# A change to a kernel

A Trainium2 kernel in raw Bass. Each change is traced through the code before it is run; then its result is given, and at the end why.

## The inputs

From the reference program:

~~~python
D_MODEL = 1024
BATCH = 1
SEQ = 512
DEPTH = 2
N_HEADS = 16
HEAD_DIM = 64
A_HEADS = 8
B_HEADS = 8
MOBA_BLOCK = 256
MOBA_TOPK = 3
MOBA_Q_CHUNK = 64
IDX_HEADS = 16
IDX_DIM = 64
DSA_TOPK_MAX = 256
DSA_Q_CHUNK = 128
DILATED_PATTERNS = ((128, 1), (512, 4), (2048, 16))
REL_BUCKETS = 32
REL_MAX_DIST = 128
D_FF = 2816
CONV_WIDTH = 3
RMS_EPS = 1e-6
DEPTH_2 = 1
CTX_LEN = 256
GRID_W = 64
BRANCH_WIDTH = 512
N_BRANCH = 3
A_KV_HEADS = 2
WINDOW = 128
B_KV_HEADS = 2
C_HEADS = 4
C_DK = 128
C_DV = 128
CHUNK = 64
BLOCK = 128
CONV_W = 3
ROPE_THETA = 10000.0
AXIS_ROPE_DIM = HEAD_DIM // 2
N_MOD = 6
EPS = 1e-6
NEG_BIG = -1e30
PROJ_SIZES = (A_HEADS * HEAD_DIM, A_KV_HEADS * HEAD_DIM, A_KV_HEADS * HEAD_DIM,
              B_HEADS * HEAD_DIM, B_KV_HEADS * HEAD_DIM, B_KV_HEADS * HEAD_DIM,
              C_HEADS * C_DK, C_HEADS * C_DK, C_HEADS * C_DK, C_HEADS * C_DV, C_HEADS * C_DV,
              N_BRANCH * D_MODEL)
PROJ_WIDTH = sum(PROJ_SIZES)
def setup_inputs(seed=0):
    out = dict(first_inputs(seed))
    for name, value in second_inputs(seed + 1).items():
        if name != "x":
            out[name + "_2"] = value
    return out
def setup_inputs(seed=0):
    import zlib
    import numpy as np
    out = dict(_drawn_inputs(seed))
    spreads = {}
    factors = {'idx_k_norm': 4.696,
     'attn_norm': 2.96,
     'final_norm': 2.809,
     'ctx_2': 4.4,
     'b_mod_2': 2.826,
     'norm_mix_2': 7.284,
     'norm_ffn_2': 9.971,
     'sink_a_2': 8.0,
     'qn_b_2': 8.0,
     'kn_b_2': 8.0,
     'gn_c_2': 8.0,
     'b_dw_2': 23.633}
    for name, (base, spread) in spreads.items():
        noise = np.random.default_rng([zlib.crc32(name.encode()), seed]).standard_normal(out[name].shape)
        drawn = base * np.exp(spread * noise) if base else spread * noise
        out[name] = jnp.asarray(drawn.astype(out[name].dtype))
    for name, factor in factors.items():
        out[name] = (out[name] * factor).astype(out[name].dtype)
    return out
~~~

## The kernel

This version passes the check below. Parts that the changes do not touch are left out, as marked.

~~~python
import math
from contextlib import ExitStack
import numpy as np
import concourse.bass as bass
from concourse import mybir
F = mybir.dt.float32
R = mybir.dt.float32r
U8 = mybir.dt.uint8
ALU = mybir.AluOpType
ACT = mybir.ActivationFunctionType
AX = mybir.AxisListType
S = 512
D = 1024
KD = 8
DFF = 2816
HALF = 11
# ... lines 17 to 38 left out
MERGE = [(2 * p + j, br) for p in range(4) for br in range(3) for j in range(2)]
EARLY = ((0, 4), (4, 5), (5, 6), (6, 7), (7, 12))
N_EARLY = 12
def gate_unit(n):
    m, br = MERGE[n]
# ... lines 44 to 68 left out
    for n, (m, br) in enumerate(MERGE):
# ... lines 70 to 83 left out
    def up(self, step, by=1):
        self.n += by
        self.value[step] = self.n
        return self.sem, by
    def at(self, step):
        return self.sem, 0 if self.counting else self.value[step]
# ... lines 90 to 97 left out
        self.do, self.seen = do, {}
    def wait_ge(self, sem, value):
        if self.seen.get(id(sem), 0) < value:
            self.do.wait_ge(sem, value)
            self.seen[id(sem)] = value
# ... lines 103 to 106 left out
def build_in(nc, t, out, ctx):
# ... lines 108 to 115 left out
    def sb(name, shape, dt=F, at=None):
        n = int(np.prod(shape[1:])) * (1 if dt == U8 else 4)
        n = (n + 63) // 64 * 64
        if at is None:
            off = top[0]
            top[0] += n
        else:
            off = at
        assert off + n <= nc.sbuf_usable_end, (name, off + n)
        return nc.alloc_sbuf_tensor_at(name, list(shape), dt, offset=off)
    psum = ctx.enter_context(nc.psum_tensor("psum", [128, 4096], F))
    ps = [psum[:, i * 1024:i * 1024 + 1024] for i in range(4)]
    bank = [psum[:, i * 512:i * 512 + 512] for i in range(8)]
# ... lines 129 to 136 left out
    XT = sb("XT", [128, KD, S])
    hH = sb("hH", [128, KD, S], R)
    hL = sb("hL", [128, KD, S], R)
    NR, NH = 3, 3
# ... lines 141 to 149 left out
    sq = [sb(f"sq{i}", [128, S]) for i in range(2)]
# ... lines 151 to 155 left out
    ssum = sb("ssum", [128, S])
    mark1 = top[0]
# ... lines 158 to 178 left out
    top[0] = mark1
    gH = sb("gH", [128, HALF, S], R)
    gL = sb("gL", [128, HALF, S], R)
# ... lines 182 to 184 left out
    cbc1 = sb("cbc1", [128, D])
    ctx_at = top[0]
    mjunk = sb("mjunk", [128, D])
    ctxT = sb("ctxT", [128, KD, CTX], at=ctx_at)
    sq_eps = sb("sq_eps", [128, S], at=ctx_at)
    top[0] = ctx_at + 8192
    cbc = [sb("cbc0", [128, D]), cbc1]
# ... lines 192 to 199 stand in the diff
    hcH = sb("hcH", [128, KD, CTX], R, at=hc_at)
    hcL = sb("hcL", [128, KD, CTX], R, at=hc_at + 8192)
    top[0] = mark1
    mixed2 = sb("mixed2", [128, 8, S])
    yc_at = top[0]
    yc = sb("yc", [128, 4, S])
    mark3 = top[0]
# ... lines 207 to 236 left out
    lfH, lfL = sb("lfH", [128, 6, 128], R), sb("lfL", [128, 6, 128], R)
# ... lines 238 to 242 left out
    Z = [in_blocks(ssum[:, :]), in_blocks(hf[1][:, :])]
    scT = in_blocks(hf[0][:, :])
    qa = [in_blocks(sq[i][:, :]) for i in range(2)]
    st8 = [sb(f"st{i}", [128, 3, 128], at=tails[3 + i]) for i in range(3)]
    f6 = sb("f6", [128, 2, 6], at=mark4 + 8192)
    f6r = sb("f6r", [128, 6], at=mark4 + 8192 + 64)
    e4f = E4[:, :, :, :].rearrange("p a b c -> p (a b c)")
# ... lines 250 to 262 stand in the diff
        return XT[:, n, :] if n < 7 else XT[:, 7, :] if n == 11 else hcG[:, n - 7, :]
    def state(d, c):
        n_ = 4 * d + c
# ... lines 266 to 280 left out
    d_rope, d_park, d_back = several("d_rope", 2), signal("d_park"), several("d_back", 4)
    w_hi, w_lo, gemm = signal("w_hi"), signal("w_lo"), signal("gemm")
    ev_a, ev_v = signal("ev_a"), signal("ev_v")
    eps_s, x_s, sq_s, ss_v, ss_p, tot = (signal(x) for x in ("eps_s", "x_s", "sq_s", "ss_v", "ss_p", "tot"))
# ... lines 285 to 296 left out
    cv_a, cv_v, sg_a, sg_p, gh_s, gl_s = (signal(x) for x in ("cv_a", "cv_v", "sg_a", "sg_p", "gh_s", "gl_s"))
# ... lines 298 to 301 left out
    hn_s, hn_mm, hn_ln, hn_rs, hn_x = (signal(x) for x in ("hn_s", "hn_mm", "hn_ln", "hn_rs", "hn_x"))
    t6_mm, t6_c = signal("t6_mm"), signal("t6_c")
    g_k, g_fa, g_fv, g_fe, g_lt, g_lh, g_ll = (signal("g_" + x) for x in ("k", "fa", "fv", "fe", "lt", "lh", "ll"))
    g_kt, g_cu, g_e, g_kd, g_dc, g_E, g_kv, g_st = (
        signal("g_" + x) for x in ("kt", "cu", "e", "kd", "dc", "E", "kv", "st"))
# ... lines 307 to 309 left out
    g_oc, g_ty, g_tz = signal("g_oc"), signal("g_ty"), signal("g_tz")
    y_h, y_lv, y_lp, m_g, m_v, m_p, m_h, m_l, fin_s = (
        signal(x) for x in ("y_h", "y_lv", "y_lp", "m_g", "m_v", "m_p", "m_h", "m_l", "fin_s"))
    units = weight_units()
    at = {u: n for n, u in enumerate(units)}
# ... lines 315 to 321 stand in the diff
            return wHx[apart[n]][:]
        if n in apart and buf is wLb:
            return wLx[apart[n]][:]
        return buf[n % 3][:, :kt * nc_]
# ... lines 326 to 334 left out
    def ac_high(ac, n):
        if n < len(units):
            ac.wait_ge(*d_raw[n % NR].at(n))
# ... lines 338 to 344 stand in the diff
            ve.wait_ge(*w_hi.at(n))
            ve.do.tensor_tensor(flat_of(wLb, n), flat_of(rawb, n), flat_of(wHb, n).bitcast(F),
                                ALU.subtract).then_inc(*w_lo.up(n))
    def pe_steps(pe, n, parts, group):
        H, L, kt = tiles_of(wHb, n), tiles_of(wLb, n), size(n)[0]
        pe.wait_ge(*low_at(n))
        for k in range(kt):
            for high, low, o, ready in parts:
                ready(k)
                pe.do.matmul(o, H[:, k, :], high(k), start=k == 0, stop=False)
                pe.do.matmul(o, H[:, k, :], low(k), start=False, stop=False)
                ins = pe.do.matmul(o, L[:, k, :], high(k), start=False, stop=k == kt - 1)
            if k == kt - 1:
                ins.then_inc(*gemm.up(n))
            if k % group == group - 1:
                yield
    def pe_unit(pe, n, *parts):
        for _ in pe_steps(pe, n, parts, size(n)[0]):
            pass
    def tiles(z):
        return lambda k: z[:, k, :]
    def norm_ready(pe, z, split):
        def ready(k):
            pe.wait_ge(*hl_v.at((z, k, 1) if z == "ffn2" else (z, k)))
        return tiles(split[0]), tiles(split[1]), ready
    def h_part(pe, z, o):
        high, low, ready = norm_ready(pe, z, (hH, hL))
        return high, low, o, ready
    def c_part(pe, o):
        high, low, ready = norm_ready(pe, "ctx", (hcH, hcL))
# ... lines 375 to 380 left out
    def add_square(lane, own, z, k, n):
# ... lines 382 to 384 left out
        lane.do.tensor_tensor(ssum[:, :n], ssum[:, :n], sq[k % 2][:, :n], ALU.add).then_inc(*own.up((z, k)))
    def pe_total(pe, z, n):
        pe.wait_ge(*(ss_v if z == "attn0" else ss_p).at((z, 5)))
        pe.do.matmul(bank[7][:, :n], C("ones"), ssum[:, :n], start=True, stop=False)
        pe.wait_ge(*sq_s.at((z, 6)))
        pe.do.matmul(bank[7][:, :n], C("ones"), sq[0][:, :n], start=False, stop=False)
        pe.wait_ge(*sq_s.at((z, 7)))
        pe.do.matmul(bank[7][:, :n], C("ones"), sq[1][:, :n], start=False, stop=True).then_inc(*tot.up(z))
    def ac_scale(ac, z, n, to=rs):
        ac.wait_ge(*tot.at(z))
        ac.wait_ge(*eps_s.at(0))
        ac.do.activation(to[:, :n], bank[7][:, :n], ACT.Ln, scale=1.0 / D,
# ... lines 397 to 403 stand in the diff
        ac.wait_ge(*ss_p.at((z, k - 2)))
        ac.do.activation(sq[k % 2][:, tokens(t)], xt(k)[:, tokens(t)], ACT.Square).then_inc(*sq_s.up((z, k, t)))
    def po_half_square(po, z, k, t):
        po.wait_ge(*sq_s.at((z, k, t)))
        po.wait_ge(*ss_p.at((z, 5) if k == 6 else (z, 6, t)))
        po.do.tensor_tensor(ssum[:, tokens(t)], ssum[:, tokens(t)], sq[k % 2][:, tokens(t)],
                            ALU.add).then_inc(*ss_p.up((z, k, t)))
    def pe_half_total(pe, z, k, t):
# ... lines 412 to 414 left out
        ins = pe.do.matmul(bank[7][:, tokens(t)], C("ones"), ssum[:, tokens(t)], start=True, stop=k == 7)
        if k == 7:
            ins.then_inc(*tot.up((z, t)))
    def pe_end_total(pe, z):
        pe.wait_ge(*sq_s.at((z, 7, 1)))
        pe.do.matmul(bank[7][:, tokens(1)], C("ones"), sq[1][:, tokens(1)], start=False, stop=True).then_inc(*tot.up((z, 1)))
    def ac_half_scale(ac, z, t):
        ac.wait_ge(*tot.at((z, t)))
        ac.wait_ge(*eps_s.at(0))
        ac.do.activation(rs[:, tokens(t)], bank[7][:, tokens(t)], ACT.Ln, scale=1.0 / D,
# ... lines 425 to 431 stand in the diff
                if t == 0:
                    pe.wait_ge(*low_at(n))
                    pe.wait_ge(*x_s.at((key, m - 3)))
# ... lines 435 to 441 stand in the diff
                for k in range(last + 1):
                    pe_tile(pe, n, part, k, t == 1 and k == last, half_a.up((key, m)) if t == 0 and k == last else None)
                    if (t, m, k) == (1, 6, 5):
                        pe_half_total(pe, z, 7, 0)
                    elif (t, m, k) == (1, 7, 9):
                        pe_half_total(pe, z, 6, 1)
    def ve_half_tile(ve, key, n, m, t, scale):
        ve.wait_ge(*(gemm.at(n) if t else half_a.at((key, m))))
        ve.wait_ge(*x_before(key, m))
        x_ = xt(m)[:, tokens(t)]
        ve.do.scalar_tensor_tensor(x_, bank[tile_banks[m, t]][:, tokens(t)], scale, x_, ALU.mult,
                                   ALU.add).then_inc(*x_s.up((key, m) if t else (key, m, 0)))
# ... lines 454 to 462 left out
    def ve_half_low(ve, k, t):
        ve.wait_ge(*hh_s.at(("ffn2", k, t)))
        ve.do.scalar_tensor_tensor(hL[:, k, tokens(t)], hf[k % 2][:, tokens(t)], shift_f(k),
                                   hH[:, k, tokens(t)].bitcast(F), ALU.add, ALU.subtract).then_inc(*hl_v.up(("ffn2", k, t)))
    def ac_gain(ac, z, k):
        ac.do.activation(hH[:, k, :], xt(k), ACT.Identity, scale=M(z, k, k + 1)).then_inc(*hh_s.up((z, k)))
    def ve_gain(ve, z, k):
        ve.wait_ge(*hh_s.at((z, k)))
        ve.do.scalar_tensor_tensor(hL[:, k, :], xt(k), M(z, k, k + 1), hH[:, k, :].bitcast(F), ALU.mult,
                                   ALU.subtract).then_inc(*hl_v.up((z, k)))
# ... lines 473 to 558 left out
        return next(x for x in fill[layer] if x.kind == kind and x.c == p)
# ... lines 560 to 567 left out
    def layer_order(a):
        if a.layer == 1:
            out_ = [("ticks", 24)]
            per = [(3, 3)] * 28 + [(2, 2)] * 6 + [(0, 0)]
            last = 8 + 32
        else:
            out_ = [("ticks", 80)]
# ... lines 575 to 582 left out
    def follow(a, ticks, steps, index=None, keep=None):
        for what, n in layer_order(a):
# ... lines 585 to 597 left out
    def pe_fill(pe, layer):
# ... lines 599 to 603 left out
        def mixed(half):
            def ready(k):
                pe.wait_ge(*at_low.at((attn[layer].key, 4 * half + k)))
            return lambda k: mixH[:, 4 * half + k, :], lambda k: mixL[:, 4 * half + k, :], ready
        for x in fill[layer]:
# ... lines 609 to 612 left out
            if x.kind == "wo":
                high, low, ready = mixed(x.half)
# ... lines 615 to 823 left out
    def wide_parts(s, u):
        g, _, i = wide_at(s)
# ... lines 826 to 914 left out
    def ac_wide(ac):
        for s in range(wide_n + 2):
# ... lines 917 to 934 left out
            if s >= 2 and (s - 2) % 4 == 3:
                q = s - 2
                g, c, _ = wide_at(q)
# ... lines 938 to 981 left out
        for n, _ in enumerate(steps):
# ... lines 983 to 1125 left out
    def po_masked(po, a):
        steps = [s for s in range(32) if is_masked(a, s)]
# ... lines 1128 to 1159 left out
    def po_squares(po, z, m, n=S):
# ... lines 1161 to 1217 left out
    def pe_ffn(pe, layer):
        up, down, z = f"up{layer}", f"dn{layer}", normed[layer]
# ... lines 1220 to 1223 left out
        for half in range(2):
            for j in range(HALF):
                n = half * HALF + j
                for what, u, b in (("v", n, j % 2), ("g", 22 + n, 2 + j % 2)):
# ... lines 1228 to 1234 left out
                    elif layer == 2:
                        pe.wait_ge(*x_s.at(("wout", 7)))
                    elif what == "v":
                        pe.wait_ge(*at_m.at((attn[layer].key, 31, 1)))
                    else:
                        pe.wait_ge(*x_s.at(((f"wo{layer}", 1), 7)))
# ... lines 1241 to 1243 left out
            def ready(k, half=half):
                pe.wait_ge(*gl_s.at((layer, half, k)))
            for m in range(8):
                if layer == 2 and half == 1 and m >= 6:
                    continue
                if m >= 3:
                    pe.wait_ge(*x_s.at(((down, half), m - 3)))
                elif half == 1:
                    pe.wait_ge(*x_s.at(((down, 0), (6, 7, 5)[m])))
                else:
                    pe.wait_ge(*(x_s.at(("wout", (6, 7, 5)[m])) if layer == 2 else at_low.at((attn[layer].key, 7))))
                steps = pe_steps(pe, at[down, half * 8 + m], [(tiles(gH), tiles(gL), bank[4 + m % 3], ready)], 1)
                if m == 0:
                    first = steps
                if m < 2:
                    for _ in range(HALF - 1):
                        next(steps)
                if layer == 1 and half == 1 and m == 7:
                    for _ in range(HALF - 2):
                        next(steps)
                    pe_end_sums(pe)
                if m:
                    for x in (first, steps) if m == 1 else (steps,):
                        for _ in x:
                            pass
                if layer == 1 and half == 0 and m == 4:
# ... lines 1270 to 1277 stand in the diff
        pe.wait_ge(*ss_p.at(("end1", 5)))
        pe.do.matmul(bank[7], C("ones"), ssum[:], start=True, stop=False)
        pe.wait_ge(*sq_s.at(("end1", 6)))
        pe.do.matmul(bank[7], C("ones"), sq[0][:], start=False, stop=False)
        pe.wait_ge(*x_s.at((("dn1", 1), 5)))
        pe.wait_ge(*sgv.at("eps"))
        pe.do.matmul(bank[6], C("ones"), ssum_g[:], start=True, stop=False)
    def pe_last_sums(pe):
        pe.wait_ge(*sg2.at(7))
        pe.do.matmul(bank[6], C("ones"), hf[0][:], start=False, stop=False)
        pe.wait_ge(*sg2.at("eps"))
# ... lines 1289 to 1297 stand in the diff
                    lambda k: pe.wait_ge(*hl_v.at(("ffn2", k, t))))
        for n, _ in ns:
            pe.wait_ge(*low_at(n))
        for k in range(KD):
            for n, b in ns:
# ... lines 1303 to 1309 stand in the diff
                    pe_tile(pe, n, part(b, 1), k, k == KD - 1)
    def ac_ffn(ac, layer):
        up, down, z = f"up{layer}", f"dn{layer}", normed[layer]
# ... lines 1313 to 1316 left out
        else:
            ac_half_scale(ac, z, 0)
            ac.wait_ge(*x_s.at(("wout", 6)))
            ac_half_square(ac, z, 6, 1)
            for k in range(KD):
                ac_half_high(ac, k, 0)
                if k == 2:
                    ac.wait_ge(*x_s.at(("wout", 7)))
                    ac_half_square(ac, z, 7, 1)
            ac_half_scale(ac, z, 1)
            for k in range(KD):
                ac_half_high(ac, k, 1)
        j0 = (TAPS2 if layer == 2 else TAPS1)[0][1]
        for half in range(2):
            for j in range(HALF):
# ... lines 1332 to 1338 stand in the diff
                        ac.wait_ge(*gemm.at(at[up, u]))
                    m = n - 2 if j >= 2 else (10, 9)[j] if half else None
                    if m is not None:
# ... lines 1342 to 1347 left out
                ac.wait_ge(*cv_v.at((layer, n, "g")))
                if m is not None:
                    ac.wait_ge(*gl_s.at((layer, m // HALF, m % HALF)))
                ac.do.activation(sg[q][:], cg_[q][:], ACT.Silu).then_inc(*sg_a.up((layer, n)))
                ac.wait_ge(*sg_p.at((layer, n)))
                if half == 1:
                    ac.wait_ge(*gemm.at(at[down, 7]))
                ac.do.activation(gH[:, j, :], sg[q][:], ACT.Copy).then_inc(*gh_s.up((layer, n)))
# ... lines 1356 to 1366 left out
            for m in range(8):
                if layer == 2 and half == 1 and m >= 6:
                    ac.wait_ge(*x_s.at(((down, 1), m, 0)))
# ... lines 1370 to 1375 left out
                if half == 1:
# ... lines 1377 to 1393 left out
                    if layer == 0:
                        ac.wait_ge(*gemm.at(at["up0", 43]))
# ... lines 1396 to 1405 left out
    def ve_ffn(ve, layer, scale=None):
        up, down, z = f"up{layer}", f"dn{layer}", normed[layer]
# ... lines 1408 to 1412 left out
        else:
            ve.wait_ge(*m_p.at((7, 2)))
            for t in range(2):
# ... lines 1416 to 1422 left out
                ve_half_low(ve, KD - 1, t)
        for half in range(2):
            for j in range(HALF):
                n = half * HALF + j
                q = j % 2
                for what, u, b, dst in (("v", n, q, cv), ("g", 22 + n, 2 + q, cg_)):
                    d, of_ = dst[q], bank[b]
                    if layer < 2:
                        of_ = scaled[what]
                        ve.wait_ge(*gemm.at(at[up, u]))
# ... lines 1433 to 1439 stand in the diff
                        to, of = (d[:, off:], of_[:, :S - off]) if off > 0 else (d[:, :S + off], of_[:, -off:])
                        if i:
                            ve.wait_ge(*cv_v.at((layer, n, what, 0)))
                        ve.do.scalar_tensor_tensor(to, of, w_, to, ALU.mult, ALU.add).then_inc(
                            *cv_v.up((layer, n, what) if i else (layer, n, what, 0)))
                if layer < 2:
                    ve_mods(ve, layer, mod_units(layer, half, j))
            for m in range(8):
                n = at[down, half * 8 + m]
                if layer == 2 and half == 1 and m >= 6:
                    ve_half_tile(ve, (down, 1), n, m, 0, scale(m))
# ... lines 1451 to 1455 left out
                else:
                    ve.wait_ge(*gemm.at(n))
                    ve.wait_ge(*x_before((down, half), m))
                    ve.do.scalar_tensor_tensor(xt(m), bank[4 + m % 3], scale(m), xt(m), ALU.mult,
                                               ALU.add).then_inc(*x_s.up(((down, half), m)))
                if not (layer == 1 and half == 1 and m == 7):
                    ve_low(ve, n + 3)
                if half == 1 and layer == 1 and 0 < m < 7:
# ... lines 1464 to 1466 left out
                    ve.do.tensor_tensor(ssum_g[:], ssum_g[:], hf[0][:], ALU.add).then_inc(*sgv.up(m))
# ... lines 1468 to 1471 left out
                if half == 1 and layer == 1 and m == 6:
                    ve.wait_ge(*sgv.at(6))
                    ve.wait_ge(*ss_p.at(("end1", 5)))
                    ve.do.scalar_tensor_tensor(ssum_g[:], ssum[:], EPS, ssum_g[:], ALU.mult, ALU.add).then_inc(*sgv.up("sum"))
# ... lines 1476 to 1519 left out
    def sp_ffn(sp, layer):
        up, down = f"up{layer}", f"dn{layer}"
# ... lines 1522 to 1607 left out
    def ac_head_square(ac, key):
        src, _, _, squares, _, _ = head_rows(key)
        ac.do.activation(squares, src, ACT.Square).then_inc(*hn_s.up(key))
    def pe_head_sum(pe, key):
        _, _, _, squares, _, b = head_rows(key)
        pe.wait_ge(*hn_s.at(key))
        pe.do.matmul(b, C("blk"), squares, start=True, stop=True).then_inc(*hn_mm.up(key))
    def ac_head_log(ac, key):
        _, _, _, _, factor, b = head_rows(key)
        ac.wait_ge(*hn_mm.at(key))
        ac.do.activation(factor, b, ACT.Ln, scale=1.0 / 64, bias=eps_t[:, 0:1]).then_inc(*hn_ln.up(key))
# ... lines 1619 to 1621 left out
        ac.do.activation(factor, factor, ACT.Exp, scale=-0.5).then_inc(*hn_rs.up(key))
    def ve_head(ve, key):
        src, _, gain, _, factor, _ = head_rows(key)
# ... lines 1625 to 1627 left out
    def pe_tile(pe, n, part, k, last=False, tell=None):
        high, low, o, ready = part
        H, L, kt = tiles_of(wHb, n), tiles_of(wLb, n), size(n)[0]
# ... lines 1631 to 1646 left out
    def pe_block2(pe):
        ns = [unit2(*x) for x in front2]
# ... lines 1649 to 1657 left out
        for slot in range(KD + 4):
# ... lines 1659 to 1663 left out
        for k, _ in enumerate(pe_steps(pe, unit2("v", 1, 0), [h_part(pe, "mix2", bank[0]), c_part(pe, bank[1][:, :CTX])], 1)):
# ... lines 1665 to 1674 left out
        for k, _ in enumerate(pe_steps(pe, unit2("q", 0, 0), [h_part(pe, "mix2", bank[6])], 1)):
# ... lines 1676 to 1679 left out
        for k, _ in enumerate(pe_steps(pe, unit2("q", 0, 1), [h_part(pe, "mix2", bank[0])], 1)):
# ... lines 1681 to 1684 left out
        for k, _ in enumerate(pe_steps(pe, unit2("q", 0, 2), [h_part(pe, "mix2", bank[2])], 1)):
# ... lines 1686 to 1690 left out
        for k, _ in enumerate(pe_steps(pe, unit2("q", 0, 3), [h_part(pe, "mix2", bank[1])], 1)):
# ... lines 1692 to 1694 left out
    def ac_evict2(ac, kind, g, c):
# ... lines 1696 to 1700 left out
        to = vtmp[g][:, 0:S] if kind == "v" else ktmp[g]
# ... lines 1702 to 1710 left out
        ac.do.activation(qtmp[c], bank[b], ACT.Copy, scale=(-0.125, 1.0)[g]).then_inc(*ev_a.up(n))
# ... lines 1712 to 1747 left out
        ve.do.tensor_tensor(sc1[:, 48:56], gm, M("final"), ALU.mult).then_inc(*bl.up("gmf"))
# ... lines 1749 to 1788 left out
            ve.do.scalar_tensor_tensor(xt(k), xt(k), M("final", k, k + 1), rs[:], ALU.mult,
                                       ALU.mult).then_inc(*x_s.up(("fin1", k)))
    def po_block2(po):
        ffn1_done(po)
        for key in ropes2:
# ... lines 1794 to 1825 left out
    def ac_queries(ac):
        for c in range(4):
            for i in range(4):
                if i == 3:
# ... lines 1830 to 1832 left out
                    ac.wait_ge(*hn_mm.at(query_before(("q", 1, c))))
# ... lines 1834 to 1868 left out
    def g_order():
        out_ = [("ticks", 0, 6), ("fb", 0, 0), ("ticks", 0, 99)]
# ... lines 1871 to 1895 stand in the diff
        f, v, q, b, s = [(at["win", n + h], x) for n, x in ((16, "f"), (24, "v"), (12, "q"), (20, "b"), (28, "s"))]
        return [f, v, b, q, s] if h else [q, f, v, b, s]
# ... lines 1898 to 1906 left out
        return ev_a.at(n if what in "qsg" else (n, "ctx"))
    def pe_heads(pe, h):
# ... lines 1909 to 1911 left out
        for n, what in fill_units(h):
# ... lines 1913 to 1916 left out
            elif what == "f" and h >= 2:
                pe.wait_ge(*hn_ln.at(("t", h - 2)))
# ... lines 1919 to 1930 left out
        for n, what in fill_units(h):
# ... lines 1932 to 1963 left out
        for n, what in fill_units(h):
# ... lines 1965 to 1970 left out
    def ticks(gens, make, lane, h, n):
        if h not in gens:
            gens[h] = make(lane, h)
        for _ in range(n):
# ... lines 1975 to 1979 left out
    def pe_tail(pe, h):
        pe.wait_ge(*hn_s.at(("t", h)))
        pe.wait_ge(*g_cp.at((h, 1, 7)))
        pe.do.matmul(tail_bank(h), C("ones"), sq[0][:], start=True, stop=True).then_inc(*hn_mm.up(("t", h)))
    def ac_tail_square(ac, h):
        ac.wait_ge(*g_o.at(h))
        ac.do.activation(sq[0][:], bank[2], ACT.Square).then_inc(*hn_s.up(("t", h)))
# ... lines 1987 to 1991 left out
    def ac_tail(ac, h):
        ac.wait_ge(*hn_mm.at(("t", h)))
        if h:
            ac.wait_ge(*g_tz.at(h - 1))
        ac.do.activation(rs[:], tail_bank(h), ACT.Ln, scale=1.0 / 128, bias=eps_t[:, 0:1]).then_inc(*hn_ln.up(("t", h)))
        ac.wait_ge(*hn_ln.at(("t", h)))
        ac.do.activation(rs[:], rs[:], ACT.Exp, scale=-0.5).then_inc(*hn_rs.up(("t", h)))
    def ve_tail(ve, h):
        ve.wait_ge(*hn_rs.at(("t", h)))
        if h < 3:
            ve.do.tensor_tensor(rs[:], XT[:, 7, :], rs[:], ALU.mult).then_inc(*g_ty.up(h))
        else:
            ve.do.scalar_tensor_tensor(rs[:], bank[2], M("gn"), rs[:], ALU.mult, ALU.mult).then_inc(*g_ty.up(h))
    def po_tail(po, h):
        po.wait_ge(*g_ty.at(h))
        po.wait_ge(*ev_a.at(at["win", 28 + h]))
        po.do.tensor_tensor(yc[:, h, :], yc[:, h, :], rs[:], ALU.mult).then_inc(*g_tz.up(h))
    def ac_split(ac, c):
        ac.do.activation(yH(c), branch(c), ACT.Copy).then_inc(*y_h.up(c))
    def ve_split(ve, c):
        ve.wait_ge(*y_h.at(c))
        ve.do.tensor_tensor(yL[:, c, :], branch(c), yH(c).bitcast(F), ALU.subtract).then_inc(*y_lv.up(c))
# ... lines 2014 to 2131 left out
    def ac_recurrence(ac, gens):
        g_begin(ac)
        for x in order_g:
            what, h, d = x[0], x[1], x[2] if len(x) > 2 else None
            if what == "ticks":
# ... lines 2137 to 2148 stand in the diff
                    ac_sigmoid(ac, n)
            elif what == "fb":
                ac.wait_ge(*g_fv.at((h, d, 1)))
# ... lines 2152 to 2160 left out
            elif what == "lf":
                ac.wait_ge(*g_lt.at((h, d)))
                ac.do.activation(lfH[:, 0:4, :], b3(bank[4], 4), ACT.Copy).then_inc(*g_lh.up((h, d, 0)))
                ac.do.activation(lfH[:, 4:6, :], b3(bank[5][:, :CTX], 2), ACT.Copy).then_inc(*g_lh.up((h, d, 1)))
# ... lines 2165 to 2173 left out
            elif what == "decay":
                grp = x[3]
                for c in range(4):
                    ac.wait_ge(*g_dc.at((h, d, grp, c)))
# ... lines 2178 to 2208 left out
    def ve_recurrence(ve, gens):
        g_begin(ve)
        scored = None
        for x in order_g:
            what, h, d = x[0], x[1], x[2] if len(x) > 2 else None
            if what == "ticks":
                ticks(gens, ve_heads, ve, h, d)
            elif what == "fb":
                if (h, d) == (0, 0):
# ... lines 2218 to 2224 stand in the diff
                ve.do.tensor_tensor(lfL[:, 0:4, :], b3(bank[4], 4), lfH[:, 0:4, :].bitcast(F),
                                    ALU.subtract).then_inc(*g_ll.up((h, d, 0)))
                ve.wait_ge(*g_lh.at((h, d, 1)))
                ve.do.tensor_tensor(lfL[:, 4:6, :], b3(bank[5][:, :CTX], 2), lfH[:, 4:6, :].bitcast(F),
                                    ALU.subtract).then_inc(*g_ll.up((h, d, 1)))
            elif what == "v6":
# ... lines 2231 to 2237 stand in the diff
            elif what == "kt":
                ve.wait_ge(*g_kt.at((h, d)))
                ve.wait_ge(*g_e.at((h, d, 0)))
# ... lines 2241 to 2244 left out
            elif what == "state":
                first, second = ((4, 5), (5, 4))[d]
                s0 = (0, 3)[d]
                if x[3] == 0:
# ... lines 2249 to 2254 left out
                    ve.do.scalar_tensor_tensor(state(d, s0), state(d, s0), f6[:, d, second:second + 1], b128(3, second - 4),
                                               ALU.mult, ALU.add).then_inc(*g_st.up((h, d, 1)))
                    continue
                for i, c in enumerate(((0, 1, 2), (3, 2, 1))[d]):
                    to = c + (1, -1)[d]
                    ve.wait_ge(*g_st.at((h, d, 1 + i)))
                    ve.do.scalar_tensor_tensor(state(d, to), state(d, c), f6[:, d, c:c + 1], b128(2, c),
                                               ALU.mult, ALU.add).then_inc(*g_st.up((h, d, 2 + i)))
# ... lines 2263 to 2267 left out
            elif what == "qa":
                ve.wait_ge(*g_E.at((h, d, 0, 3)))
                ve.wait_ge(*ev_a.at(at["win", 12 + h]))
                if h:
                    ve.wait_ge(*g_o.at(h - 1))
                    ve.wait_ge(*hn_mm.at(("t", h - 1)))
# ... lines 2274 to 2290 left out
    def po_recurrence(po):
        g_begin(po)
        for x in order_g:
# ... lines 2294 to 2296 left out
            elif what == "zp":
# ... lines 2298 to 2300 left out
                po.do.tensor_tensor(Z[0], in_blocks(kcc[0][:, 0:S]), in_blocks(kcc[1][:, 0:S]), ALU.add).then_inc(*g_zi.up(h))
# ... lines 2302 to 2309 left out
    def sp_recurrence(sp):
        g_begin(sp)
        sp.do.dma_start(e4f, t["decay"].rearrange("p a b -> p (a b)")).then_inc(*d_dec.up(0, 16))
        sp.wait_ge(*bl.at("dec"))
        sp.do.dma_start(lmf, t["lmask"]).then_inc(*d_lm.up(0, 16))
        for n, _ in fill_units(0)[-3:]:
# ... lines 2316 to 2319 left out
    def pe_merge(pe):
        for n, (m, br) in enumerate(MERGE):
            z = n % 2
            def ready(k, br=br):
                pe.wait_ge(*y_lv.at(4 * br + k))
            if n >= N_EARLY:
                pe.wait_ge(*m_g.at(MERGE[n - 2]))
# ... lines 2327 to 2329 left out
            if n >= 2:
                pe.wait_ge(*m_v.at(MERGE[n - 2]))
            else:
# ... lines 2333 to 2353 stand in the diff
                ac.wait_ge(*g_tz.at(3))
                ac_split(ac, 11)
            if n >= N_EARLY:
                ac_high(ac, at[gate_unit(n)] + 3)
# ... lines 2358 to 2370 stand in the diff
            ac.wait_ge(*x_s.at(("wout", m)))
            if m == 0:
                ac.wait_ge(*m_v.at((7, 2)))
            ac_square(ac, "ffn2", m, xt(m))
        for m in (6, 7):
# ... lines 2376 to 2388 stand in the diff
                ve_low(ve, at[gate_unit(n)] + 3)
            ve_low(ve, at["wbr", 8 * br + m] + 3)
# ... lines 2391 to 2407 stand in the diff
            ve.wait_ge(*x_before("wout", m))
            ve.do.scalar_tensor_tensor(xt(m), bank[4 + m % 3], modT[:, 16 + m, 0:1], xt(m), ALU.mult,
                                       ALU.add).then_inc(*x_s.up(("wout", m)))
            ve_low(ve, n + 3)
        ve_wout_half(ve, 6, 0)
# ... lines 2413 to 2436 stand in the diff
            for m in (6, 7):
                po_half_square(po, "ffn2", m, t)
    def sp_merge(sp):
        for n, (m, br) in enumerate(MERGE):
            if n >= N_EARLY:
                sp_raw(sp, at[gate_unit(n)] + 6)
            sp_raw(sp, at["wbr", 8 * br + m] + 6)
            if n >= 10 and n % 2 == 0 and n < 18:
                i = (n - 10) // 2
                sp.wait_ge(*m_v.at(MERGE[2 * i]))
                sp.wait_ge(*m_v.at(MERGE[2 * i + 1 if i < 3 else 11]))
                sp.do.dma_start(XT[:, 2 * i:2 * i + 2, :], t["park"][:, 2 * i:2 * i + 2, :]).then_inc(*d_back[i].up(0, 16))
        sp_units(sp, "wout", 0, 8)
    def shift_f(k):
        return modT[:, 24 + k, 0:1]
    def tensor_program(pe):
        follow(E0, pe_fill(pe, 0), pe_pairs(pe, E0), lambda n: pe_index(pe, n))
        pe_ffn(pe, 0)
# ... lines 2455 to 2458 left out
        beside(pe_wide(pe), lambda: ticks(gens, pe_heads, pe, 0, 1))
# ... lines 2460 to 2462 left out
    def scalar_program(ac):
# ... lines 2464 to 2477 left out
        for m in (6, 7):
            ac.wait_ge(*x_s.at((("dn2", 1), m)))
# ... lines 2480 to 2525 left out
        for n, _ in fill_units(0)[:-3]:
# ... lines 2527 to 2544 left out
    def _(e):
        sync_program(Lane(e))
    @blk.tensor
    def _(e):
        tensor_program(Lane(e))
    @blk.vector
    def _(e):
        vector_program(Lane(e))
    @blk.scalar
    def _(e):
        scalar_program(Lane(e))
    @blk.gpsimd
    def _(e):
# ... lines 2558 to 2579 left out
        up = tt_ >= mid
# ... lines 2581 to 2611 left out
def pack(w, kt=None):
# ... lines 2613 to 2665 left out
def kernel(**inputs):
# ... lines 2667 to 2672 left out
    t["park"] = nc.dram_tensor("park", (128, KD, S), F, kind="Internal").ap()
# ... lines 2674 to 2679 left out
~~~

## The check

Each version is built for the chip and then run in the instruction-level simulator with its race detector on. The run must end, and the outputs must be finite and agree with the reference within bounds. A version can fail by a data race, a semaphore race, a deadlock, NaN or inf, wrong values, a read of memory that it has not written, or a refusal by the build. The simulator fills memory that was never written with NaN and refuses most reads of bytes that still belong to an earlier tile.

## Change 1, to the kernel above

~~~diff
--- before.py
+++ after.py
@@ -192,8 +192,8 @@
     mbuf = [sb(f"mbuf{i}", [128, D]) for i in range(4)]
     rc = sb("rc", [128, CTX])
     hx = [sb(f"hx{i}", [128, CTX]) for i in range(2)]
-    wHx, wLx = [[sb(f"w{x}x{i}", [128, D], R, at=mark1 + HALF * S * 4 + 6144 + 4096 * (2 * i + (x == "L")))
-                 for i in range(2)] for x in "HL"]
+    wHx, wLx = [[sb(f"w{x}x{i}", [128, D], R, at=mark1 + (HALF * S * 4, 0)[i == 2] + 6144 + 4096 * (2 * (i % 2) + (x == "L")))
+                 for i in range(3)] for x in "HL"]
     ssum_g = hf[1]
     scaled = {"v": hf[0], "g": hf[1]}
     hc_at = mark1 + 2 * HALF * S * 4
@@ -250,13 +250,14 @@
     lmf = e4f[:, 0:15 * 128].rearrange("p (m n) -> p m n", m=15)
     yHs = [sb(f"yH{i}", [128, 4, S], R, at=x) for i, x in enumerate((hc_at, mark3, mark4))]
     yL = sb("yL", [128, 12, S], R, at=mark1)
-    acc = [ssum, sb("acc1", [128, S], at=mark3 + 8192)]
+    acc1 = sb("acc1", [128, S], at=mark3 + 8192)
     assert mark3 + 8192 + 2048 <= mark4
     hcG = sb("hcG", [128, 4, S], at=hc_at + 8192)
     top[0] = hc_at + 16384
     mH = sb("mH", [128, KD, S], R)
     mLs = [sb(f"mL{k}", [128, S], R) for k in range(7)] + [sb("mL7", [128, S], R, at=hc_at + 8192)]
     gt, tmp = sq, hf
+    accs = [ssum[:], acc1[:], sq[0][:], sq[1][:], ssum[:], acc1[:], hcG[:, 1, :], hcG[:, 2, :]]
     def yH(c):
         return yHs[c // 4][:, c % 4, :]
     def gate_at(n):
@@ -315,7 +316,12 @@
     def size(n):
         name = units[n][0]
         return KTS[name], (16 if name == "wi" else 128)
-    apart = {at["up2", 22]: 0, at["up2", 1]: 1}
+    apart = {at["up2", 22]: 0, at["up2", 1]: 1, at["up2", 23]: 2}
+    def unit_before(n):
+        n -= NH
+        while n in apart:
+            n -= NH
+        return n
     def flat_of(buf, n):
         kt, nc_ = size(n)
         if n in apart and buf is wHb:
@@ -338,7 +344,7 @@
             if n in apart:
                 ac.wait_ge(*gemm.at(at["wout", 0]))
             elif n >= NH:
-                ac.wait_ge(*gemm.at(n - NH))
+                ac.wait_ge(*gemm.at(unit_before(n)))
             ac.do.activation(flat_of(wHb, n), flat_of(rawb, n), ACT.Copy).then_inc(*w_hi.up(n))
     def ve_low(ve, n):
         if n < len(units):
@@ -397,7 +403,7 @@
                          bias=eps_t[:, 0:1]).then_inc(*rs_ln.up(z))
         ac.wait_ge(*rs_ln.at(z))
         ac.do.activation(to[:, :n], to[:, :n], ACT.Exp, scale=-0.5).then_inc(*rs_s.up(z))
-    tile_banks = {(6, 0): 4, (7, 0): 5, (6, 1): 6, (7, 1): 3}
+    tile_banks = {(6, 0): 4, (7, 0): 5, (6, 1): 6, (7, 1): 4}
     def tokens(t):
         return slice(256 * t, 256 * t + 256)
     def ac_half_square(ac, z, k, t):
@@ -425,7 +431,7 @@
                          bias=eps_t[:, 0:1]).then_inc(*rs_ln.up((z, t)))
         ac.wait_ge(*rs_ln.at((z, t)))
         ac.do.activation(rs[:, tokens(t)], rs[:, tokens(t)], ACT.Exp, scale=-0.5).then_inc(*rs_s.up((z, t)))
-    def pe_last_tiles(pe, z, key, ns, high, low, ready, free):
+    def pe_last_tiles(pe, z, key, ns, high, low, ready):
         for t in range(2):
             for m in (6, 7):
                 n = ns[m - 6]
@@ -435,7 +441,7 @@
                 elif m == 6:
                     pe.wait_ge(*x_s.at((key, 5)))
                 else:
-                    free()
+                    pe.wait_ge(*x_s.at((key, 6, 0)))
                 part = (lambda k, t=t: high(k)[:, tokens(t)], lambda k, t=t: low(k)[:, tokens(t)],
                         bank[tile_banks[m, t]][:, tokens(t)], ready)
                 last = size(n)[0] - 1
@@ -1270,8 +1276,7 @@
                     pe.wait_ge(*rs_ln.at("ffn1"))
                     pe_total(pe, "ctx", CTX)
         if layer == 2:
-            pe_last_tiles(pe, "final", (down, 1), (at[down, 14], at[down, 15]), tiles(gH), tiles(gL), ready,
-                          lambda: pe.wait_ge(*cv_v.at((2, 20, "g"))))
+            pe_last_tiles(pe, "final", (down, 1), (at[down, 14], at[down, 15]), tiles(gH), tiles(gL), ready)
             pe_end_total(pe, "final")
     def pe_end_sums(pe):
         pe.wait_ge(*rs_ln.at("ctx"))
@@ -1289,9 +1294,11 @@
         pe.do.matmul(bank[6], C("ones"), sq_eps[:], start=False, stop=True).then_inc(*rr_mm.up(0))
         pe.wait_ge(*sq_s.at(("end1", 7)))
         pe.do.matmul(bank[7], C("ones"), sq[1][:], start=False, stop=True).then_inc(*tot.up("end1"))
-    first_units = {(0, "v"): 0, (0, "g"): 2, (1, "v"): 1}
+    first_units = {(0, "v"): 0, (0, "g"): 2, (1, "v"): 1, (1, "g"): 3}
     def pe_first_units(pe):
         pe.wait_ge(*m_v.at((7, 2)))
+        pe.wait_ge(*g_ty.at(3))
+        pe.wait_ge(*hn_ln.at(("t", 3)))
         ns = [(at["up2", n if what == "v" else 22 + n], b) for (n, what), b in first_units.items()]
         def part(b, t):
             return (lambda k: hH[:, k, tokens(t)], lambda k: hL[:, k, tokens(t)], bank[b][:, tokens(t)],
@@ -1303,7 +1310,7 @@
                 pe_tile(pe, n, part(b, 0), k)
             if k == 2:
                 pe_half_total(pe, "ffn2", 7, 1)
-        for slot in range(KD + 4):
+        for slot in range(KD + 2 * len(ns) - 2):
             for i, (n, b) in enumerate(ns):
                 if 0 <= slot - 2 * i < KD:
                     k = slot - 2 * i
@@ -1332,7 +1339,8 @@
                 n = half * HALF + j
                 q = j % 2
                 for what, u, b, dst in (("v", n, q, cv), ("g", 22 + n, 2 + q, cg_)):
-                    ac_high(ac, at[up, u] + 3)
+                    if at[up, u] + 3 not in apart:
+                        ac_high(ac, at[up, u] + 3)
                     if layer < 2:
                         ac.wait_ge(*up_s.at((layer, n, what)))
                     else:
@@ -1433,7 +1441,8 @@
                         if n:
                             ve.wait_ge(*cv_v.at((layer, n - 1, what)))
                         ve.do.tensor_tensor(of_[:], bank[b], rs[:], ALU.mult).then_inc(*up_s.up((layer, n, what)))
-                    ve_low(ve, at[up, u] + 3)
+                    if at[up, u] + 3 not in apart:
+                        ve_low(ve, at[up, u] + 3)
                     ve.wait_ge(*cv_a.at((layer, n, what)))
                     for i, (off, tap) in enumerate(taps):
                         w_ = M(cw, tap * 44 + u, tap * 44 + u + 1)
@@ -1871,25 +1880,32 @@
         for h in range(4):
             for d in range(2):
                 nxt = turn_after(h, d)
-                out_ += [("lf", h, d), ("zp", h, d) if d else ("v6", h, d), ("ticks", h + 1, 2 if d else 3)]
+                out_ += [("lf", h, d), ("zp", h, d) if d else ("v6", h, d)]
+                out_ += [("yh", 4 * d), ("yh", 4 * d + 1), ("yh", 4 * d + 2), ("yl", 4 * d)] if h == 3 else []
+                out_ += [("ticks", h + 1, 2 if d else 3)]
                 out_ += [("tsum", h - 1)] if h and d == 0 else []
-                out_ += [("kt", h, d), ("ticks", h + 1, 2), ("decay", h, d, 0), ("kv", h, d), ("make", h, d, 1),
+                out_ += [("kt", h, d)]
+                out_ += [("yl", 4 * d + 1), ("yl", 4 * d + 2)] if h == 3 else []
+                out_ += [("ticks", h + 1, 2), ("decay", h, d, 0), ("kv", h, d), ("make", h, d, 1),
                          ("state", h, d, 0)]
                 out_ += [("ticks", h + 1, 1), ("zi", h, d), ("ticks", h + 1, 1)] if d else [("ticks", h + 1, 2)]
                 out_ += [("state", h, d, 1), ("make", h, d, 2), ("qa", h, d), ("make", h, d, 3), ("use", h, d, 1)]
+                out_ += [("yh", 4 * d + 3)] if h == 3 else []
                 out_ += [("tail", h - 1)] if h and d == 0 else []
                 out_ += [("ticks", h + 1, 2 if d else 1), ("use", h, d, 2), ("decay", h, d, 1)]
                 out_ += [("yc", h - 1)] if h and d == 0 else []
                 out_ += [("fa", *nxt)] if nxt else [("sigmoids", h, d)]
-                out_ += [("ticks", h + 1, 2), ("make", h, d, 4), ("make", h, d, 5), ("use", h, d, 3), ("ticks", h + 1, 2),
-                         ("make", h, d, 6), ("use", h, d, 4)]
+                out_ += [("ticks", h + 1, 2), ("make", h, d, 4), ("make", h, d, 5), ("use", h, d, 3)]
+                out_ += [("yl", 4 * d + 3)] if h == 3 else []
+                out_ += [("ticks", h + 1, 2), ("make", h, d, 6), ("use", h, d, 4)]
                 out_ += [("fv", *nxt)] if nxt else []
-                out_ += [("split", 4 * d, 0), ("split", 4 * d + 1, 0)] if h == 3 else []
                 out_ += [("ticks", h + 1, 1), ("make", h, d, 7), ("use", h, d, 5), ("ticks", h + 1, 1), ("use", h, d, 6)]
                 out_ += [("fb", *nxt)] if nxt else []
-                out_ += [("split", 4 * d + 2, 0), ("split", 4 * d + 3, 0)] if h == 3 else []
                 out_ += [("ticks", h + 1, 2), ("use", h, d, 7)]
-            out_ += [("ticks", h + 1, 4), ("out", h)] + ([("o", h)] if h < 3 else []) + [("ticks", h + 1, 99)]
+            out_ += [(x, c) for c in (8, 9, 10) for x in ("yh", "yl")] if h == 3 else []
+            out_ += [("ticks", h + 1, 4), ("out", h), ("o", h)]
+            out_ += [("ticks", h + 1, 2), ("tsum", h), ("tail", h), ("yc", h)] if h == 3 else []
+            out_ += [("ticks", h + 1, 99)]
         return out_
     order_g = g_order()
     def g_units(h):
@@ -2137,12 +2153,15 @@
                 ticks(gens, ac_heads, ac, h, d)
             elif what == "fa":
                 ac_forget(ac, h, d)
-            elif what == "split":
+            elif what == "yh":
                 if h < 4:
                     ac.wait_ge(*gemm.at(at["win", 23]))
-                else:
+                elif h < 8:
                     ac.wait_ge(*g_fv.at((3, 1, 2)))
                     ac.wait_ge(*t6_mm.at(("h", 3)))
+                else:
+                    ac.wait_ge(*g_dc.at((3, 1, 1, 3)))
+                    ac.wait_ge(*g_tz.at(h - 8))
                 ac_split(ac, h)
             elif what == "sigmoids":
                 for n in range(7):
@@ -2218,7 +2237,7 @@
                     ve_masks(ve)
             elif what == "fv":
                 ve_forget(ve, h, d)
-            elif what == "split":
+            elif what == "yl":
                 ve_split(ve, h)
             elif what == "lf":
                 ve.wait_ge(*g_lh.at((h, d, 0)))
@@ -2231,7 +2250,7 @@
                 if h:
                     ve.wait_ge(*g_o.at(h - 1))
                 ve_turn6(ve, ("h", h), [vr[:, 0:3, :], vr[:, 3:6, :]], 6, 7)
-            elif what == "o":
+            elif what == "o" and h < 3:
                 ve_output(ve, h)
             elif what == "yc":
                 ve_tail(ve, h)
@@ -2333,21 +2352,25 @@
                 pe.wait_ge(*g_E.at((3, 1, 1, 3)))
             pe_unit(pe, at["wbr", 8 * br + m], (lambda k, br=br: yH(4 * br + k),
                                                 lambda k, br=br: yL[:, 4 * br + k, :], bank[6 + z], ready))
-            if n == 0:
-                pe_tail(pe, 3)
-        for m in range(6):
+        steps = [pe_steps(pe, at["wout", m], [(tiles(mH), lambda k: mLs[k][:], bank[4 + m], lambda k: pe.wait_ge(*m_l.at(k)))], 1)
+                 for m in range(2)]
+        for one in steps:
+            for _ in range(KD - 1):
+                next(one)
+        for one in steps:
+            next(one)
+        for m in range(2, 6):
             if m >= 3:
                 pe.wait_ge(*x_s.at(("wout", m - 3)))
             elif m == 2:
                 pe.wait_ge(*m_v.at((6, 2)))
             pe_unit(pe, at["wout", m], (tiles(mH), lambda k: mLs[k][:], bank[4 + m % 3], lambda k: pe.wait_ge(*m_l.at(k))))
         pe_last_tiles(pe, "ffn2", "wout", (at["wout", 6], at["wout", 7]), tiles(mH), lambda k: mLs[k][:],
-                      lambda k: pe.wait_ge(*m_l.at(k)), lambda: pe.wait_ge(*hn_ln.at(("t", 3))))
+                      lambda k: pe.wait_ge(*m_l.at(k)))
+    def ac_merged(ac, m):
+        ac.wait_ge(*m_p.at((m, 2)))
+        ac.do.activation(mH[:, m, :], accs[m], ACT.Copy).then_inc(*m_h.up(m))
     def ac_merge(ac):
-        ac_tail_square(ac, 3)
-        for c in range(8, 11):
-            ac_split(ac, c)
-        ac_tail(ac, 3)
         for n, (m, br) in enumerate(MERGE):
             z = n % 2
             if n == 2:
@@ -2358,13 +2381,16 @@
                 ac.wait_ge(*gemm.at(at[gate_unit(n)]))
                 if n >= N_EARLY + 2:
                     ac.wait_ge(*m_v.at(MERGE[n - 2]))
+                else:
+                    ac.wait_ge(*m_l.at(2 + z))
                 ac.do.activation(gt[z][:], bank[z], ACT.Sigmoid).then_inc(*m_g.up((m, br)))
             elif n >= 7:
                 ac_sigmoid(ac, n)
             ac_high(ac, at["wbr", 8 * br + m] + 3)
-            if br == 2:
-                ac.wait_ge(*m_p.at((m, 2)))
-                ac.do.activation(mH[:, m, :], acc[m % 2][:], ACT.Copy).then_inc(*m_h.up(m))
+            if n >= 2 and MERGE[n - 2][1] == 2:
+                ac_merged(ac, MERGE[n - 2][0])
+        ac_merged(ac, 6)
+        ac_merged(ac, 7)
         ac.do.preload_act_table_set("natural_log")
         for m in range(6):
             ac_high(ac, at["wout", m] + 3)
@@ -2376,13 +2402,11 @@
             ac_high(ac, at["wout", m] + 3)
             ac.wait_ge(*x_s.at(("wout", m, 0)))
             ac_half_square(ac, "ffn2", m, 0)
+        ac_high(ac, at["up2", 23])
     def ve_merge(ve):
         ve.wait_ge(*g_o.at(3))
-        for c in range(8, 11):
-            ve_split(ve, c)
-        ve_tail(ve, 3)
         for n, (m, br) in enumerate(MERGE):
-            z, j = n % 2, m % 2
+            z = n % 2
             if n == 3:
                 ve_split(ve, 11)
             if n >= N_EARLY:
@@ -2391,17 +2415,19 @@
             ve.wait_ge(*gemm.at(at["wbr", 8 * br + m]))
             ve.wait_ge(*m_g.at((m, br)))
             if br == 0:
-                if m >= 2:
-                    ve.wait_ge(*m_h.at(m - 2))
-                    ve.wait_ge(*m_l.at(m - 2))
-                to = acc[j]
+                if m == 2:
+                    ve.wait_ge(*hn_mm.at(("t", 3)))
+                elif m in (4, 5):
+                    ve.wait_ge(*m_h.at(m - 4))
+                    ve.wait_ge(*m_l.at(m - 4))
+                to = accs[m]
             else:
                 users = [x for i, x in enumerate(MERGE) if i < n and i % 2 == z and x[1]]
                 if users:
                     ve.wait_ge(*m_p.at(users[-1]))
-                to = tmp[z]
+                to = tmp[z][:]
             gate = gate_at(n) if n < N_EARLY else gt[z][:]
-            ve.do.tensor_tensor(to[:], bank[6 + z], gate, ALU.mult).then_inc(*m_v.up((m, br)))
+            ve.do.tensor_tensor(to, bank[6 + z], gate, ALU.mult).then_inc(*m_v.up((m, br)))
         for m in range(6):
             n = at["wout", m]
             ve.wait_ge(*gemm.at(n))
@@ -2413,24 +2439,23 @@
         ve_low(ve, at["wout", 6] + 3)
         ve_wout_half(ve, 7, 0)
         ve_low(ve, at["wout", 7] + 3)
+        ve_low(ve, at["up2", 23])
         ve_wout_half(ve, 6, 1)
     def ve_wout_half(ve, m, t):
         ve_half_tile(ve, "wout", at["wout", m], m, t, modT[:, 16 + m, 0:1])
     def po_merge(po):
-        po_tail(po, 3)
         for n, (m, br) in enumerate(MERGE):
-            j = m % 2
             if br:
                 po.wait_ge(*m_v.at((m, br)))
                 if br == 2:
                     po.wait_ge(*m_p.at((m, 1)))
-                po.do.tensor_tensor(acc[j][:], acc[j][:], tmp[n % 2][:], ALU.add).then_inc(*m_p.up((m, br)))
+                po.do.tensor_tensor(accs[m], accs[m], tmp[n % 2][:], ALU.add).then_inc(*m_p.up((m, br)))
             if br == 2:
                 po.wait_ge(*m_h.at(m))
                 po.wait_ge(*m_p.at((m, 2)))
                 if m == 7:
                     po.wait_ge(*m_v.at(MERGE[7]))
-                po.do.tensor_tensor(mLs[m][:], acc[j][:], mH[:, m, :].bitcast(F), ALU.subtract).then_inc(*m_l.up(m))
+                po.do.tensor_tensor(mLs[m][:], accs[m], mH[:, m, :].bitcast(F), ALU.subtract).then_inc(*m_l.up(m))
         for m in range(6):
             po_squares(po, "ffn2", m)
         for t in range(2):
~~~

### Trace

1. Hunks in the diff's order.
 - `wHx`/`wLx`: a third pair, `i == 2`, at mark1 + 6144 (H) and mark1 + 10240 (L), 4096 bytes each.
 - `acc` becomes `acc1` and `accs`, eight views over ssum, acc1, sq[0], sq[1], ssum, acc1, hcG[1], hcG[2].
 - `apart` gains `up2 23` as slot 2; `unit_before` skips apart units; `ac_high` uses it.
 - `tile_banks[(7,1)]` goes from 3 to 4; `pe_last_tiles` loses `free` and waits `x_s (key,6,0)`.
 - `first_units` gains `(1,"g")` in bank 3; `pe_first_units` gains waits `g_ty.at(3)` and `hn_ln ("t",3)`; the slot count becomes KD + 2*len - 2.
 - `ac_ffn`/`ve_ffn` skip high and low for apart units.
 - `g_order`: split becomes yh/yl, and the h = 3 tail moves inside the recurrence.
 - `pe_merge`, `ac_merge`, `ve_merge`, `po_merge`: tail removed, wout 0 and 1 interleaved, accumulators renamed.

2. Slot count. The old value was KD+4 = 12 with three units; the new one is 8+8-2 = 14. For i = 3, slot - 6 reaches 7 at slot 13. This closes.

3. Third apart buffer. H spans mark1+6144..10240 and L spans 10240..14336. At mark1 lie `yL` [128,12,512], 2048 bytes per row, and gH, 11 rows of 2048. H therefore covers yL rows 3 and 4, and L covers rows 5 and 6; in gH the same rows 3 to 6. Who reads yL 3 to 6 last? The wbr units of br 0 (rows 0-3) and br 1 (rows 4-7), last at m = 7. `ac_high(at["up2",23])` waits on `gemm.at(at["wout",0])`, which follows every wbr matmul on PE, and the Trainium skill's TensorE page states that MATMULs complete in program order. That orders the overwrite.

4. Does gH overwrite rows 3 to 6 before up2 23 has been read? gH[:, 3] is written in ffn 2 at half 0, j = 3, after `sg_p (2,3)`, which descends from the convolution of unit 3 and so from PE past its units. `pe_first_units` runs the four first units before the remaining up2 units, and up2 23 is (1,"g"). gH row 3 needs the v of unit 3, later on PE. Closed by PE order.

5. Raw slot: `rawb` holds NR = 3 units. If up2 23 sits at position p in `units`, `ac_high` at the end of ac_merge waits `d_raw` for p. The `wout 7` high call is n+3. With wout 0..7 at w..w+7 and up2 in the order v0, g0, v1, g1, these are w+8 to w+11. `at["wout",7]+3` = w+10 = up2 1 and the new call makes w+11 = up2 23. ac_ffn's first call is for (v,0): w+8+3 = w+11, in apart and skipped; (g,0): w+12 continues. Each unit is split once.

6. `unit_before`: w+12 - 3 = w+9, which is up2 22 (apart), minus 3 = w+6. wHb slot (w+12)%3 = w%3, last used by w+6, so this is right. w+13: w+10 apart, then w+7. w+14: w+11 apart, then w+8 = up2 0, not apart, slot (w+2)%3, the same as w+8. Right. The raw buffer refill of up2 23 is by SP: `sp_units(sp,"wout",0,8)` and later loads; sp_raw's waits are left out, though they go by w_lo of n-3, and unit w+8's high comes in the wout 5 call. No cycle shows.

7. Is w_lo for w+11 issued before PE needs it? `ve_low(ve, at["up2",23])` stands after the wout 7 half 0 and before `ve_wout_half(6,1)`. It waits `w_hi`, which ACT emits after `ac_half_square(ffn2,7,0)`. That square needs x_s (wout,7,0), already issued on VectorE, and `ss_p (z,5)`, from Pool after `po_squares` m 0 to 5. ACT's calls before it need x_s only up to (wout,7,0). No cycle: PE's (6,1) tile needs x_s (key,5), and (7,1) needs x_s (6,0).

8. Bank 4 for (7,1). Bank 4 columns 0-255 held (6,0); (7,1) writes columns 256-511. The first matmul's start clears written bits over the whole 2 KiB bank, but (6,0) has finished by then. VectorE's read of (6,0) ends with x_s (key,6,0), and the new wait covers it. For dn2, x_s ((down,1),6,0) is emitted by `ve_half_tile(..., m, 0)`. The bank 4 users before that are m = 3, whose read is covered for (6,0) by x_s (key,3). Closed.

9. Bank 3 for up2 23. It was occupied by the (7,1) wout tile and earlier by the h = 3 tail. The new waits `g_ty 3` and `hn_ln ("t",3)` cover bank 2's read in `ve_tail` and the Ln read of the tail bank. ve_ffn's layer 2 reads "g" j = 1 at bank 2+1 = 3, matching.

10. wout 0 and 1 interleaved use banks 4 and 5: `bank[4 + m]`. Who last used banks 4 and 5? The recurrence (decay), closed by earlier waits as before. Steps with group 1 yield at each k; next is called KD-1 = 7 times, giving k 0 to 6. The eighth next yields again after k = 7, since 7 % 1 == 0, so StopIteration is not raised. gemm for wout 0 increments, then wout 1, in order. But the ready wait of m_l(0) to m_l(6) precedes both k = 7 steps, and `low_at(wout 1)` is waited by the second generator after seven k steps of the first. w_lo of wout 1 comes from a wbr call at +3, independent of gemm(wout 0): its slot predecessor is w+1-3. Closed.

11. ACT's `ac_high` for wout 2 is called at the last wbr (n = 23) and waits gemm(w-1), the last wbr. It precedes `ac_merged(6)` and `ac_merged(7)`. `ac_high` at n = 23 for w+2 therefore needs gemm(w-1); PE's w-1 needs m_v(MERGE[21]) only. VectorE at n = 23 calls ve_low for w+2, after which m_v(7,2) follows gemm(w-1) and m_g(7,2), issued before. No cycle.

12. Accumulators. m = 2 uses sq[0], m = 3 sq[1], while `gt, tmp = sq, hf`, and gt[z] is written by Sigmoid from n >= 12. MERGE runs p = 0: (0,0),(1,0),(0,1),(1,1),(0,2),(1,2); p = 1 is n 6-11 with m 2, 3; n >= 12 is m 4 to 7. At n = 12, 13 ACT waits `m_l.at(2+z)`, Pool's last read of accs[2], accs[3]. In ACT's order, `ac_merged(2)` (n-2 = 10) happens at loop n = 12 after the Sigmoid at n = 12. But m_l(2) comes from Pool after `po.wait_ge(*m_h.at(2))`, and m_h(2) is issued only by `ac_merged(ac, 2)`.

13. Does MERGE[10] equal (2,2)? p = 1: n = 6 (2,0), 7 (3,0), 8 (2,1), 9 (3,1), 10 (2,2), 11 (3,2). Yes. In the loop at n = 12 the branch `if n >= N_EARLY` comes first, and its `else: ac.wait_ge(*m_l.at(2 + z))` with z = 0 awaits m_l(2). The call `if n >= 2 and MERGE[n - 2][1] == 2: ac_merged(ac, MERGE[n - 2][0])` stands below it, after `ac_high`. So ACT blocks at n = 12 on m_l(2), Pool blocks on m_h(2), and m_h(2) sits behind ACT's own wait.

14. Could the wait be vacuous? `at(step)` returns `0 if self.counting else self.value[step]`, so the real build waits on the value recorded for step 2. m_l is raised only in po_merge, in the order m = 0, 1, 2, so the value is 3. Pool cannot pass `po.wait_ge(*m_h.at(m))` for m = 2. m_h(2) has value 3 and only `ac_merged` raises it: calls at n = 6 (m 0), n = 7 (m 1), then n = 12 (m 2). The left-out lines between the printed hunks of ac_merge are covered by context: the hunk from `ac_split(ac, 11)` to `ac_merged(ac, 7)` is contiguous, and `if n == 2:` precedes it. The cycle holds.

15. The remaining places, briefly. hcG rows 1, 2 for m 6, 7 against `gate_at`, and mL7 at hc_at + 8192 (hcG row 0), do not coincide in bytes. Moving the tail into the recurrence relies partly on left-out dispatch lines; nothing there comes out as a certain fault.

16. Weighing. On every schedule ScalarE would stop at the n = 12 gate, Pool at m_h(2), and then PE and VectorE behind m_g of n = 12. Any earlier fault would be only possible. The forecast is a deadlock.

Verdict before the run: it deadlocks (chance of passing: 4 in 100).

### Result

The version deadlocked.

~~~text
DeadlockException: Deadlock detected!
simulate(): machine quiescent with 7 timeline(s) still parked — deadlock:
  Core 0: PL waits for ACT, ACT waits for PL.
  Core 0: PL is stuck at I-22281 (EventSemaphore, just before kernel.py:2458): m_h (Sem242) is 2 and must be >= 3. ACT I-21125 (Activation, kernel.py:2372) would add 1, but comes 3 instructions after I-21120, where ACT is stuck; 5 more instructions would add to it.
  Core 0: ACT is stuck at I-21120 (Activation, kernel.py:2386): m_l (Sem243) is 2 and must be >= 3. PL I-22282 (TensorTensor, kernel.py:2458) would add 1, but comes 1 instruction after I-22281, where PL is stuck; 5 more instructions would add to it.
  Core 0: SP is stuck at I-922 (DMACopy, kernel.py:340): w_lo (Sem134) is 270 and must be >= 271. DVE I-17570 (TensorTensor, kernel.py:352) would add 1, but DVE is stuck at it; 87 more instructions would add to it.
  Core 0: DVE is stuck at I-17570 (TensorTensor, kernel.py:352): w_hi (Sem133) is 270 and must be >= 271. ACT I-21123 (Activation, kernel.py:348) would add 1, but comes 2 instructions after I-21120, where ACT is stuck; 87 more instructions would add to it.
  Core 0: PE is stuck at I-11384 (EventSemaphore, just before kernel.py:360): m_g (Sem239) is 12 and must be >= 13. ACT I-21120 (Activation, kernel.py:2386) would add 1, but ACT is stuck at it; 11 more instructions would add to it.
~~~

## Trying a fix

Step 13 names this cycle: ScalarE's `m_l` wait for 3 (kernel.py:2386) precedes `ac_merged(2)` (2372), while Pool awaits `m_h` 3 (2458). Repair can raise `m_h` before each gate that waits on `m_l`; moving `ac_merged` before the gate serves n = 12 and 13, keeping the protective wait.

~~~diff
--- before.py
+++ after.py
@@ -2377,4 +2377,6 @@
                 ac.wait_ge(*g_tz.at(3))
                 ac_split(ac, 11)
+            if n >= 2 and MERGE[n - 2][1] == 2:
+                ac_merged(ac, MERGE[n - 2][0])
             if n >= N_EARLY:
                 ac_high(ac, at[gate_unit(n)] + 3)
@@ -2388,6 +2390,4 @@
                 ac_sigmoid(ac, n)
             ac_high(ac, at["wbr", 8 * br + m] + 3)
-            if n >= 2 and MERGE[n - 2][1] == 2:
-                ac_merged(ac, MERGE[n - 2][0])
         ac_merged(ac, 6)
         ac_merged(ac, 7)
~~~

At n = 12 and 13, `ac_merged` needs only `m_p` of n = 10 and 11, whose gates and likely weights ScalarE has already issued. Pool can then raise `m_l` and release the gate. The call also moves earlier at n = 6, 7, 18 and 19, where its inputs again come from two iterations before. The main risk is a race or stall in the unreached output and `up2` parts, though the printed waits close there. Chance of passing: 80 in 100.

The patched version passed the check.

The run confirms that the moved call frees the gate. The patch cures the fault on the evidence of the simulator (it was not run on a chip) and keeps the whole change. At n = 7, 18 and 19 it puts the copy before the gate too, more order than this cycle needed. The forecast's "likely weights" rests on the left-out unit order. The printed lines show no other place with this slip.

## Why change 1 failed

The rule comes from the code: a queue must not wait on an increment that depends on its own later instruction.

Before the change no such wait was needed: the accumulators were ssum and acc1, while the gates wrote `gt`, which is `sq`. The new wait guards a real overlap, so it has to stay while `accs[2]` and `accs[3]` are sq[0] and sq[1].

On a chip (not run) the same semaphore cycle would hang: the waits are in the program, and the Trainium skill's page on debugging hangs lists unsatisfiable waits as a cause.

The trace in hindsight. The trace's forecast was right, for the real cause; steps 12 to 14 decided it.

Step 10, "w_lo of wout 1 comes from a wbr call at +3": the last wbr is w-1, giving w+2. Unit w+1 likely comes from the n = 23 gate call at w-2. The unit order is left out, but the 88 outstanding w_hi increments fit alternating gates.

Step 11, "needs m_v(MERGE[21]) only": PE also waits m_g(MERGE[21]), `low_at` and y_lv.

Step 15, "do not coincide in bytes": `gate_at(8)` and `gate_at(9)` are hcG rows 1 and 2; they are used up before n = 18. `mL7` shares row 0 with `gate_at(7)`, which Pool's wait on `m_v.at(MERGE[7])` covers.

Step 16, "PE and VectorE behind m_g": VectorE is stuck on w_hi at 270.

Steps 5 and 9 rested partly on left-out lines. The patched version leaves the banks and the third weight pair as the change made them, so its pass bears them out in simulation.

To carry over. When a wait is added, as for a reused buffer, or an instruction that feeds a wait is moved, follow the awaited increment back through every engine. Check that no link is issued later on the waiting queue, especially where the same change delays a call by two trips.
